# A change to a kernel

A Trainium2 kernel in raw Bass. Each change is traced through the code before it is run; then its result is given, and at the end why.

## The inputs

From the reference program:

~~~python
D_MODEL = 2048
BATCH = 1
SEQ = 256
DEPTH = 2
DEC_BATCH = 8
DEC_SEQ = 1
PAST_LEN = 2048
PAGE_SIZE = 128
N_A_LAYERS = DEPTH // 2
N_B_LAYERS = DEPTH - N_A_LAYERS
RMS_EPS = 1e-6
D_POOL = D_MODEL
POOL_WINDOWS = (2, 4, 8, 16)
N_POOL_GROUPS = len(POOL_WINDOWS)
POOL_GROUP_DIM = D_POOL // N_POOL_GROUPS
POOL_STATE = max(POOL_WINDOWS) - 1
HEAD_DIM = 128
DIL_PATTERNS = ((128, 1), (512, 4), (2048, 16))
N_DIL_GROUPS = len(DIL_PATTERNS)
HEADS_PER_GROUP = D_MODEL // 256
N_KV_HEADS = HEADS_PER_GROUP // 2
KV_DIM = N_KV_HEADS * HEAD_DIM
DIL_BLOCK = 128
MAX_WINDOW = max(w for w, _ in DIL_PATTERNS)
N_MEM = 256
MEM_HEADS = 4
MEM_HEAD_DIM = 128
MEM_DIM = MEM_HEADS * MEM_HEAD_DIM
D_FF = -(-8 * D_MODEL // (3 * 256)) * 256
kernel_name = 'yoco_pool_dilated_mem_decoder_step'
~~~

The reference program's inputs, by name, type and shape:

~~~text
x_prompt: float32 [1, 256, 2048]
x_sample: float32 [8, 1, 2048]
mem_prompt: float32 [1, 256, 2048]
state_pool: float32 [1, 8, 15, 2048]
cache_win_k: float32 [8, 2048, 4, 128]
cache_win_v: float32 [8, 2048, 4, 128]
cache_mem_k: float32 [2, 8, 256, 4, 128]
cache_mem_v: float32 [2, 8, 256, 4, 128]
norm_mix: float32 [2, 2048]
norm_mem_q: float32 [2, 2048]
norm_mem_kv: float32 [2, 2048]
norm_ffn: float32 [2, 2048]
pool_w_in: float32 [1, 2048, 2048]
pool_w_group: float32 [1, 4, 512, 512]
pool_scale: float32 [1, 2048]
pool_w_out: float32 [1, 2048, 2048]
norm_kv: float32 [2048]
w_k_shared: float32 [2048, 512]
w_v_shared: float32 [2048, 512]
dil_w_q: float32 [1, 2048, 3072]
dil_w_o: float32 [1, 1024, 2048]
mem_w_q: float32 [2, 2048, 512]
mem_w_k: float32 [2, 2048, 512]
mem_w_v: float32 [2, 2048, 512]
mem_w_o: float32 [2, 512, 2048]
ffn_w_gate: float32 [2, 2048, 5632]
ffn_w_up: float32 [2, 2048, 5632]
ffn_w_down: float32 [2, 5632, 2048]
norm_final: float32 [2048]
~~~

## The kernel

This version passes the check below. Parts that the changes do not touch are left out, as marked.

~~~python
from contextlib import ExitStack
import numpy as np
import concourse.bass as bass
from concourse import mybir
F32 = mybir.dt.float32
F32R = mybir.dt.float32r
ALU = mybir.AluOpType
ACT = mybir.ActivationFunctionType
AX = mybir.AxisListType
P = 128
D = 2048
DC = D // P
TP = 256
TS = 8
T = TP + TS
FF = 5632
FC = FF // P
MEMD = 512
NH_MEM = 4
KVH = 4
NG = 3
# ... lines 22 to 25 left out
NST = 15
# ... lines 27 to 29 left out
BLK = 2048
# ... lines 31 to 46 left out
N0, G0 = {}, {}
_n = _g = 0
for _name, _nb, _ni in PHASES:
    N0[_name], G0[_name] = _n, _g
# ... lines 51 to 54 left out
for _name, _nb, _ni in PHASES:
    if _nb == 0:
        TURN0[_name] = _t
# ... lines 58 to 64 stand in the diff
for _k, _s in CACHED:
    _c[_s] += 32 if _k == ("state", 0) else 16
    CACHED_LAND[_k] = _c[_s]
H0 = {"p": 0, "z": 8, "m0": 16, "f0": 21, "dil": 43, "m1": 55, "f1": 60}
GEN = {"memkv0": 0, "mix0": 1, "memq0": 2, "ffn0": 3, "kv": 4, "mix1": 5, "memq1": 6, "ffn1": 7}
# ... lines 70 to 76 stand in the diff
XS0 = {"memq0": 0, "ffn0": 16, "kv": 32, "mix1": 48, "memq1": 64, "ffn1": 80}
SIDE = {"xs": 0, "xt": 1, "st": 5, "vt": 7}
SQ0 = {"memq0": 0, "ffn0": 1, "kv": 2, "memq1": 3, "ffn1": 4, "final": 5}
STAT = {"mem": 1, "mix0": 2, "memq0": 3, "ffn0": 4, "kv": 5, "memq1": 6, "ffn1": 7, "final": 8}
def trunk(nc, a, o):
    (y_p, y_s, pool_p, pool_s, wk_p, wv_p, k_s, v_s, mem_k_p, mem_v_p) = o
    ctx = ExitStack()
    with ctx:
        def sb(name, shape, dt=F32):
            return ctx.enter_context(nc.sbuf_tensor(name, shape, dt))
        def sem(name):
            return ctx.enter_context(nc.semaphore(name))
        with nc.sbuf_tensor("whi", [P, NSPLIT, BLK], F32R) as whi:
            pass
        whi_flat = sb("whi_flat", [P, NSPLIT, BLK])
        with nc.sbuf_tensor("wlo", [P, NSPLIT, BLK], F32R) as wlo:
            pass
        raw = sb("raw", [P, NSPLIT, BLK])
        kx = sb("kx", [P, 2 * BLK])
        x = sb("x", [P, DC, T])
        with nc.sbuf_tensor("xs", [P, DC, 2, T], F32R) as xs:
            pass
        xs_flat = sb("xs_flat", [P, DC * 2 * T])
        with nc.sbuf_tensor("hA", [P, 8, 2, T], F32R) as hA:
            pass
        hA_flat = sb("hA_flat", [P, 8 * 2 * T])
        with nc.sbuf_tensor("hB", [P, 8, 2, T], F32R) as hB:
# ... lines 104 to 111 left out
        ident = sb("ident", [P, P])
# ... lines 113 to 116 left out
        ssq = sb("ssq", [P, 2, T])
# ... lines 118 to 123 left out
        qm = att[:, 0:4 * T].rearrange("p (h t) -> p h t", h=NH_MEM)
        NJ = P + 1
        def sample_keys():
            return kx[:, 0:TS * NG * NJ].rearrange("p (g b j) -> p g b j", g=NG, b=TS)
        def sample_values_at(kv, g, b):
            if kv == KVH - 1:
                home, at = xs_flat, 1152 + g * 1024
            elif g == 0:
                home, at = (kx, TS * NG * NJ) if b < TS - 1 else (tmp, 2064 - (TS - 1) * P)
# ... lines 133 to 138 stand in the diff
            home, at = ((kx, 0), (att, 4 * T), (kx, BLK), (hA_flat, 8 * T))[b // 2]
            return home[:, at + (b % 2) * 1024:at + (b % 2 + 1) * 1024].rearrange("p (h j) -> p h j", h=NH_MEM)
        QzD = att[:, 3168:3552].rearrange("p (k g b c) -> p k g b c", k=KVH, g=NG, b=TS)
        QzM = att[:, 3936:4064].rearrange("p (b h c) -> p b h c", b=TS, h=NH_MEM)
# ... lines 143 to 159 left out
        S = tmp[:, 0:1152]
# ... lines 161 to 165 left out
        PTm = tmp[:, 1024:1536].rearrange("p (k t) -> p k t", k=2)
# ... lines 167 to 174 left out
        sq = sb("sq", [P, 2, T])
# ... lines 176 to 180 left out
        acc = ctx.enter_context(nc.psum_tensor("acc", [P, 4, 512], F32))
        ab = ctx.enter_context(nc.psum_tensor("ab", [P, 4, 512], F32))
# ... lines 183 to 187 left out
        acc_free = sem("acc_free")
# ... lines 189 to 191 left out
        h_ready = sem("h_ready")
# ... lines 193 to 196 left out
        sq_ready, sq_added = sem("sq_ready"), sem("sq_added")
        xhi_ready, rows_summed, diag_ready = sem("xhi_ready"), sem("rows_summed"), sem("diag_ready")
        silu_ready = sem("silu_ready")
        zeros_ready = sem("zeros_ready")
        s_ready, s_free = sem("s_ready"), sem("s_free")
        nb_ready, e_ready, p_ready = sem("nb_ready"), sem("e_ready"), sem("p_ready")
# ... lines 203 to 209 stand in the diff
        rows_landed, keys_blocked, keys_stored = sem("rows_landed"), sem("keys_blocked"), sem("keys_stored")
        keys_landed, values_landed, last_values = sem("keys_landed"), sem("values_landed"), sem("last_values")
        y_ready = sem("y_ready")
        y_out = [sem("y_out0"), sem("y_out1")]
        rms_ready = sem("rms_ready")
        y_stored = sem("y_stored")
        stored = [sem("stored0"), sem("stored1")]
# ... lines 217 to 222 stand in the diff
        vrep_in = sem("vrep_in")
        def counter():
            seen = {}
            def following(eng, which):
                seen[which.name] = seen.get(which.name, 0) + 1
                eng.wait_ge(which, seen[which.name])
            return following
        def kcols(w, k0, nk, c0, nco):
            return w[k0 * P:(k0 + nk) * P, c0:c0 + nco].rearrange("(k p) c -> p k c", p=P)
        def pair_block(w, j, i):
            return kcols(w, 8 * i, 8, 256 * j, 256)
        def quad_block(w, i, k0=0):
            return kcols(w, k0, 4, 512 * i, 512)
        def weight_source(n):
# ... lines 237 to 263 left out
            layer, kind, part = int(name[1]), name[2], int(name[3])
# ... lines 265 to 273 left out
        def cached(key, j=0):
            s = CACHED_SLOT[key]
            if key[0] == "mem":
                return hA_flat[:, key[1] * BLK:(key[1] + 1) * BLK]
            if key == ("x", 0):
                return tmp[:, 0:BLK]
            if key == ("x", 1):
                return kv_flat[:, 0:BLK]
            if key == ("x", 2):
                return mKT[0:2 * TS, 0, :, :].rearrange("p h t -> p (h t)")
            if key[0] == "state":
                return (mKT[:, 1, :, :], mV[:, 1, :, :])[j].rearrange("p c k -> p (c k)")
            if key[0][0] == "m":
                home, at = {5: (hA_flat, 8 * T), 9: (kv_flat, 0), 10: (kx, BLK)}.get(s, (xs_flat, s * BLK))
                return home[:, at:at + BLK]
            raise KeyError(key)
        def load_cached(eng, key):
            kind, i = key
            done = cached_in[CACHED_SLOT[key]]
            if kind == "mem":
                eng.dma_start(cached(key), a["mem_prompt"][0, i * P:(i + 1) * P, :]).then_inc(done, 16)
            elif key == ("x", 0):
                eng.dma_start(cached(key), a["x_prompt"][0, 0:P, :]).then_inc(done, 16)
            elif key == ("x", 1):
                eng.dma_start(cached(key), a["x_prompt"][0, P:2 * P, :]).then_inc(done, 16)
            elif kind == "x":
                eng.dma_start(cached(key), a["x_sample"][:, 0, :].rearrange("b (h c) -> (b h) c", h=2)).then_inc(done, 16)
            elif kind == "state":
                rows = a["state_pool"][0].rearrange("b t c -> (b t) c")
                for j in range(2):
                    eng.dma_start(cached(key, j)[0:TS * NST, :], rows[:, 1024 * j:1024 * (j + 1)]).then_inc(done, 16)
            elif kind[0] == "m":
                src = a["cache_mem_k" if kind[1] == "k" else "cache_mem_v"][int(kind[2]), 2 * i:2 * i + 2]
                eng.dma_start(cached(key).rearrange("p (b k c) -> p b k c", b=2, k=2),
                              src.rearrange("b (k p) h d -> p b k (h d)", p=P)).then_inc(done, 16)
        def cached_landed(eng, key):
            eng.wait_ge(cached_in[CACHED_SLOT[key]], CACHED_LAND[key])
        def landed(eng, n, half, more=0):
# ... lines 312 to 318 left out
        def output_item(k):
            c, j = divmod(k, 2)
            rows, dst = (P, raw[:, c, :]) if c < 2 else (TS, att[0:TS, 0:D])
            g = G0["y"] + k
            banks = ab if c == 1 else acc
            at = 2 * j if c == 1 else 2 * (g % 2)
# ... lines 325 to 328 left out
        def _(eng):
# ... lines 330 to 365 left out
            while n < NBLOCKS:
                name = [p for p, nb, _ in PHASES if nb and N0[p] <= n][-1]
                if name in in_loop and n == N0[name]:
                    turns, per = in_loop[name]
                    l, part = int(name[1]), int(name[3])
# ... lines 371 to 388 left out
            for c in range(3):
                dst, src = (y_p[0, c * P:(c + 1) * P, :], raw[:, c, :]) if c < 2 else (y_s[:, 0, :], att[0:TS, 0:D])
                for k in range(2):
                    eng.wait_ge(y_out[k], c + 1)
                    cols = slice(k * 1024, (k + 1) * 1024)
                    eng.dma_start(dst[:, cols], src[:, cols]).then_inc(y_stored, 16)
            eng.wait_ge(y_stored, 16 * 6)
        @block.scalar
        def _(eng):
            at = [0]
            following = counter()
            def hi_half(n, half, more=0):
                landed(eng, n, half, more)
                nc.scalar.activation(half_block(whi, n, half), half_block(raw, n, half), ACT.Copy).then_inc(hi_ready, 1)
# ... lines 403 to 405 left out
            def upto(n):
                while at[0] <= min(n, NBLOCKS - 1):
                    hi(at[0])
                    at[0] += 1
# ... lines 410 to 425 left out
            def side_copy(k, out):
                eng.wait_ge(side_turned, k + 1)
                rows, width = out.shape
                nc.scalar.copy(out, ab[0:rows, 0:2, :].rearrange("p b c -> p (b c)")[:, 0:width]).then_inc(side_free, 1)
            def copy_item(g, out, in_):
                eng.wait_ge(acc_free, g)
                nc.scalar.copy(out, in_).then_inc(acc_free, 1)
            def gain_column(gen, m):
                return GAIN["kv"][0] + m if gen == "kv" else GAIN[gen[:-1]][int(gen[-1])] + m
            def squares(gen, j, g):
                q = SQ0[gen]
                eng.wait_ge(acc_free, g + 1)
                if j > 1 or j and q:
                    eng.wait_ge(sq_added, 8 * q + j - 1)
                nc.scalar.activation((sq if j else ssq)[:, :, :], x[:, 2 * j:2 * j + 2, :], ACT.Square).then_inc(sq_ready, 1)
            def high_tiles(gen, m0, g=None):
                if g is not None:
                    eng.wait_ge(acc_free, g + 1)
                for m in (m0, m0 + 1):
                    c = gain_column(gen, m)
                    nc.scalar.activation(xs[:, m, 0, :], x[:, m, :], ACT.Copy, scale=gains[:, c:c + 1]).then_inc(xs_high, 1)
                if g is not None:
                    squares(gen, m0 // 2, g)
            def high_items(gen, l):
                upto(N0[f"mo{l}"] + 3)
                for i in range(4):
                    for j in range(2):
# ... lines 453 to 471 stand in the diff
                def head_exp(h):
                    s = h % 2
                    softmax_exp([(Pm[:, s, q, :], ab[:, s, q * TP:(q + 1) * TP], 2 * s + q, 4 + 2 * s + q)
# ... lines 475 to 492 stand in the diff
                    def turn(i):
                        hi(n + 2, 4 * i)
                        if part == 0 and isinstance(i, int):
# ... lines 496 to 498 left out
                        eng.wait_ge(acc_free, 2 * i + (g + 1))
# ... lines 500 to 528 left out
            def high_x(gen, m, src, width):
                c = GAIN[gen[:-1]][0 if gen == "memkv0" else int(gen[-1])] + m
                return nc.scalar.activation(xs[:, m, 0, 0:width], src, ACT.Copy, scale=gains[:, c:c + 1]).then_inc(xhi_ready, 1)
            eng.dma_start(ident[:, :], a["c_ident"]).then_inc(ident_in, 16)
# ... lines 533 to 541 left out
            nc.scalar.copy(gains[:, :], ab[:, 0, 0:176]).then_inc(gains_ready, 1)
            at[0] = 1
            eng.wait_ge(gains_ready, 1)
            for m in range(DC):
# ... lines 546 to 549 left out
                if m == 4:
                    eng.wait_ge(acc_free, G0["memload1"] + 1)
                if m == 8:
                    eng.wait_ge(acc_free, G0["memload2"] + 1)
# ... lines 554 to 599 left out
                high_tiles("memq0", 2 * j, G0["wout"] + j)
# ... lines 601 to 673 left out
            for k in range(1, 6, 2):
# ... lines 675 to 677 left out
                rows, dst, src, r = output_item(k)
                nc.scalar.activation(dst, src, ACT.Copy, scale=r).then_inc(y_out[1], 1)
        @block.tensor
        def _(eng):
            mm = nc.tensor.matmul
            following = counter()
# ... lines 684 to 694 left out
            def xtile(k, width=T):
# ... lines 696 to 699 left out
            def xs_wait(gen):
                return lambda k: eng.wait_ge(xs_ready, 16 * GEN[gen] + k + 1)
            def h_wait(base):
                return lambda k: eng.wait_ge(h_ready, base + k // 2 + 1) if k % 2 == 0 else None
            def pair_item(n, g, nb, tile, ready=None, nmore=0, gmore=0, width=T, after_first=None, halves=None):
                item_free(g, gmore)
                for i in range(nb):
                    for k in range(8):
                        if k % 4 == 0:
                            block_ready(n + i, k // 4, nmore)
                        if ready is not None:
                            ready(8 * i + k)
                        for m in range(2):
                            last = products(acc[:, 2 * (g % 2) + m, 0:width], (n + i) % NSPLIT, k * 256 + m * P,
                                            tile(8 * i + k, width), i == k == 0, i == nb - 1 and k == 7)
                        if k % 4 == 3:
                            last.then_inc(half_used, 1)
                            if halves is not None and 2 * i + k // 4 in halves:
                                halves[2 * i + k // 4]()
                    if i == 0 and after_first is not None:
                        after_first()
            def pair_phase(name, items, nb, tile, ready=None, width=T, after_first=None):
                for j in range(items):
                    pair_item(N0[name] + nb * j, G0[name] + j, nb, tile, ready if j == 0 else None, width=width,
                              after_first=after_first if j == 0 else None)
# ... lines 725 to 788 left out
            def statistics(gen):
                q = SQ0[gen]
                eng.wait_ge(sq_added, 8 * (q + 1))
                mm(ab[:, 3, 0:T], ones[:, :], ssq[:, 0, :], start=True, stop=True).then_inc(stat_ready, 1)
            def final_statistics(of, first):
                for c in range(3):
                    tn = P if c < 2 else TS
                    for m in range(2):
                        last = mm(ab[0:tn, 3, 300 + c:301 + c], of[:, m, c * P:c * P + tn], ones[:, 0:1],
                                  start=first and c == m == 0, stop=not first and m == 1, skip_group_check=True)
# ... lines 799 to 810 stand in the diff
                        last = mm(ab[:, h % 2, q * TP:(q + 1) * TP], qm[:, h, q * P:(q + 1) * P], mKT[:, l, h, :],
                                  start=True, stop=True)
                    last.then_inc(s_ready, 1)
                def turn_probabilities(h):
                    following(eng, p_ready)
                    for k in range(2):
# ... lines 817 to 848 stand in the diff
                            last = mm(acc[r:r + NH_MEM, sc + q, 0:TP], QzM[:, b, h, :], KTm(b)[:, h, :],
                                      start=h == 0, stop=h == NH_MEM - 1)
                            if h == NH_MEM - 1:
                                last.then_inc(scored, 1)
                def turn_samples(q):
                    following(eng, p_ready)
                    for k in range(2):
                        last = nc.tensor.transpose(ab[:, q, k * P:(k + 1) * P], PsM[:, q, k * P:(k + 1) * P], ident[:, :])
                    last.then_inc(t_ready, 1)
                def sample_values(q, between=None):
# ... lines 859 to 861 left out
                    for k in range(2):
                        for h in range(NH_MEM):
                            for b in range(4 * q, 4 * q + 4):
                                rows = cached((f"mv{l}", b // 2)).rearrange("p (b k c) -> p b k c", b=2, k=2)
                                r = 32 * (b % 4)
                                last = mm(acc[r:r + NH_MEM, vo + q, 0:P], PTzM[:, k, b, h, :],
                                          rows[:, b % 2, k, h * P:(h + 1) * P], start=k == h == 0, stop=k == 1 and h == NH_MEM - 1)
                                if k == 1 and h == NH_MEM - 1:
                                    last.then_inc(v_used, 1)
                        if k == 0 and between is not None:
                            between()
# ... lines 873 to 896 stand in the diff
                turn_outputs(1)
            hd = H0["dil"]
            def dil_scores(h):
                a_, hh, kv = (h // 2) % 2, h % 2, h // 2
                eng.wait_ge(acc_free, G0["dq"] + 3 * (h // 2) + 3)
# ... lines 902 to 917 left out
            def dil_turn(h):
# ... lines 919 to 921 left out
                elif h:
                    eng.wait_ge(h_ready, hd + h + h // 2)
                for j, c in enumerate((TP, 0, P)):
                    last = nc.tensor.transpose(ab[:, head_bank(h), j * P:(j + 1) * P], Pn[:, c:c + P], ident[:, :])
                last.then_inc(t_ready, 1)
            def dil_out(h):
# ... lines 928 to 930 left out
                mm(ab[:, head_bank(h), P:TP], V[:, 1, v], PT[:, TP:TP + P], start=False, stop=True).then_inc(o_ready, 1)
# ... lines 932 to 942 left out
            def dil_turn_samples(kv):
                following(eng, p_ready)
                if kv < KVH - 1:
                    eng.wait_ge(h_ready, hd + 3 * kv + 2)
                for g in range(NG):
                    last = nc.tensor.transpose(ab[:, sample_bank(kv), g * P:(g + 1) * P], PsD[:, g, 0:P], ident[:, :])
                last.then_inc(t_ready, 1)
            def dil_sample_values(kv):
                following(eng, pt_ready)
                eng.wait_ge(*((values_landed, 64 * (kv + 1)) if kv < KVH - 1 else (last_values, 48)))
                for g in range(NG):
                    for q in range(2):
                        for i in range(4):
                            b = 4 * q + i
                            home, at = sample_values_at(kv, g, b)
# ... lines 958 to 960 left out
            def dil_turn_outputs(kv):
                following(eng, os_ready)
                nc.tensor.transpose(ab[:, sample_bank(kv), P:2 * P], OsD, ident[:, :]).then_inc(t_ready, 1)
            def last_turn(h):
# ... lines 965 to 967 left out
                if h < NH - 1:
                    eng.wait_ge(h_ready, hd + h + h // 2)
# ... lines 970 to 1063 left out
            pair_item(N0["memk0"], G0["memk0"], 2, xtile, width=TP,
                      halves={0: lambda: turn_x_samples(), 1: lambda: turn_x(0), 2: lambda: turn_x(1), 3: lambda: turn_x(2)})
            pair_item(N0["memk0"] + 2, G0["memk0"] + 1, 2, xtile, width=TP,
                      halves={0: lambda: turn_x(3), 1: lambda: turn_state(0), 2: lambda: turn_state(1)})
            value_phase("memv1", htile, lambda k: eng.wait_ge(low_ready, k + 1))
            pair_phase("memk1", 2, 2, htile, width=TP)
            pair_item(N0["win"], G0["win"], 2, xtile, xs_wait("mix0"),
                      after_first=lambda: row_statistics(STAT["mix0"], 2, True))
# ... lines 1072 to 1129 left out
            for k in range(6):
# ... lines 1131 to 1144 left out
                rows, t0 = (P, c * P) if c < 2 else (TS, TP)
                at = 2 * j if c == 1 else 2 * (g % 2)
# ... lines 1147 to 1151 left out
        def _(eng):
            v = nc.vector
            at = [0]
            following = counter()
# ... lines 1156 to 1160 left out
            def upto(n):
                while at[0] <= min(n, NBLOCKS - 1):
                    lo(at[0])
                    at[0] += 1
# ... lines 1165 to 1183 left out
            def split_x(gain, m0, width=T):
                def dst(m, part):
# ... lines 1186 to 1198 left out
            def add_x(g, m0):
                dst = x[:, m0:m0 + 2, :]
# ... lines 1201 to 1267 left out
            def state_turned(j):
                eng.wait_ge(side_turned, SIDE["st"] + j + 1)
                for q in range(2):
                    w = 2 << (2 * j + q)
                    rows = side_columns[:, 4 * q:4 * q + 4, 0:TS * NST].rearrange("p s (b t) -> p s b t", t=NST)
# ... lines 1273 to 1330 left out
            eng.drain()
            for j in range(8):
# ... lines 1333 to 1337 left out
                if j == 4:
                    eng.wait_ge(stored[1], STORED[1])
# ... lines 1340 to 1345 left out
                v.tensor_tensor(usm, b[:, :, TP:T], twice(R[:, TP:T]), ALU.mult).then_inc(acc_free, 1)
                eng.drain()
# ... lines 1348 to 1350 left out
                for i in range(gi + 1):
                    dst, first = (Ta, Tb)[i % 2], 2 * step - 1
                    v.tensor_tensor(dst[:, :, first:UP], src[:, :, first:UP], src[:, :, first - step:UP - step], ALU.add)
                    eng.drain()
# ... lines 1355 to 1358 left out
                eng.drain()
# ... lines 1360 to 1363 left out
                eng.drain()
                split_h(hA if j < 4 else hB, slice(2 * j % 8, 2 * j % 8 + 2), pooled)
                eng.drain()
            for gi in range(4):
                upto(N0["grp"] + gi + 2)
                for j in range(2):
                    block_used(N0["grp"] + gi)
                    eng.wait_ge(acc_free, G0["grp"] + 2 * gi + j + 1)
                    h, t = (hA, 4 * gi + 2 * j) if gi < 2 else (hB, 4 * gi + 2 * j - 8)
                    split_h(h, slice(t, t + 2), zF[:, 2 * gi + j])
            eng.drain()
            v.transpose(ut_rows, kv_flat[:, 1024:1536]).then_inc(rows_staged, 1)
            for j in range(8):
                n = N0["wout"] + 2 * j
                upto(n + 3)
                block_used(n + 1)
                add_x(G0["wout"] + j, 2 * j)
# ... lines 1381 to 1386 stand in the diff
                eng.drain()
                for i, (_, c, _) in enumerate(parts):
                    last = v.tensor_scalar(small[:, c:c + 1], small[:, c + 8:c + 9], -SCALE, None, ALU.mult)
                    if i == len(parts) - 1:
                        last.then_inc(nb_ready, 1)
            def inverses(c, n=2):
                following(eng, e_ready)
                v.reciprocal(small[:, c + 12:c + 12 + n], small[:, c + 4:c + 4 + n])
                eng.drain()
            def head_out(h, src):
                v.tensor_copy(hA[:, h, 0, 0:TP], src)
                eng.drain()
                v.tensor_tensor(hA[:, h, 1, 0:TP], src, hA[:, h, 0, 0:TP].bitcast(F32), ALU.subtract).then_inc(h_ready, 1)
            def samples_out(bank, heads, q):
                src = bank.rearrange("p (m r) -> p r m", r=32)[:, 0:heads, :]
                dst = [hA[:, 0:heads, part, TP + 4 * q:TP + 4 * q + 4] for part in range(2)]
                v.tensor_copy(dst[0], src)
                eng.drain()
                return v.tensor_tensor(dst[1], src, dst[0].bitcast(F32), ALU.subtract)
            def mem_attention(l):
                g = G0[f"mq{l}"]
                n = N0[f"mq{l}"]
                mo = N0[f"mo{l}"]
                def queries(j):
                    block_used(n + 2 * j + 1)
                    v.tensor_tensor(qm[:, 2 * j:2 * j + 2, :], banks(g + j), twice(R[:, :]), ALU.mult).then_inc(acc_free, 1)
                def head_max(h):
                    following(eng, s_ready)
                    maxima([(ab[:, h % 2, q * TP:(q + 1) * TP], 2 * (h % 2) + q, AX.X) for q in range(2)])
                def head_probabilities(h):
                    s = h % 2
                    inverses(2 * s)
# ... lines 1419 to 1430 stand in the diff
                def samples_probabilities(q):
                    inverses(16 + q, 1)
                    v.tensor_scalar(PsM[:, q, :], PsM[:, q, :], small[:, 28 + q:29 + q], None, ALU.mult).then_inc(p_ready, 1)
                def samples_turned(q):
                    following(eng, t_ready)
                    cols = ab[:, q, 0:2 * P].rearrange("p (k m r) -> p k m r", k=2, r=32)
                    dst = PTzM.rearrange("p k b h c -> p k b (h c)")
                    for k in range(2):
                        last = v.tensor_copy(dst[:, k, 4 * q:4 * q + 4, 0:16:NH_MEM + 1], cols[:, k, :, 0:NH_MEM])
                    last.then_inc(pt_ready, 1)
                def samples_rows(q):
                    eng.wait_ge(v_used, VU0[f"m{l}"] + 4 * q + 4)
                    v.tensor_copy(Os[:, q, :], acc[:, 2 * ((g + 1) % 2) + q, 0:P]).then_inc(os_ready, 1)
                eng.wait_ge(stored[0], STORED[2 if l == 0 else 4])
                eng.wait_ge(stored[1], STORED[3 if l == 0 else 5])
                upto(n + 2)
                rms(STAT[f"memq{l}"])
# ... lines 1448 to 1451 left out
                upto(mo)
                head_max(0)
                head_max(1)
# ... lines 1455 to 1481 stand in the diff
                samples_rows(1)
                following(eng, t_ready)
                samples_out(ab[:, 1, TP:TP + P], NH_MEM, 1).then_inc(h_ready, 1)
                upto(mo + 2)
# ... lines 1486 to 1498 left out
            def ffn(l, gen):
                for part in range(3):
                    n, g, turns = N0[f"f{l}g{part}"], G0[f"f{l}g{part}"], PARTS[part] // 2
                    e0 = 22 * l + sum(PARTS[:part]) // 2
                    def turn(i, h, t):
# ... lines 1504 to 1509 left out
                        v.tensor_tensor(gateF, banks(g), twice(R[:, :]), ALU.mult).then_inc(acc_free, 1)
# ... lines 1511 to 1514 left out
                        eng.drain()
                        block_used(n + 3, 4 * i)
                        v.tensor_tensor(upF, banks(g + 1), siluF, ALU.mult).then_inc(acc_free, 1)
# ... lines 1518 to 1525 stand in the diff
                    if part == 0:
                        turn(0, hA, slice(0, 2))
                        first = 1
                    with eng.Fori(first, 4) as i:
                        turn(i, hA, bass.ds(2 * i, 2))
                    with eng.Fori(4, turns) as i:
                        turn(i, hB, bass.ds(2 * i - 8, 2))
                    if part < 2:
                        nd, gd = N0[f"f{l}d{part}"], G0[f"f{l}d{part}"]
                        with eng.Fori(0, 4) as i:
                            for j in range(2):
# ... lines 1537 to 1539 left out
                                dst = x[:, bass.ds(4 * i + 2 * j, 2), :]
                                v.tensor_tensor(dst, banks(gd + j), dst, ALU.add).then_inc(acc_free, 1)
                        eng.drain()
# ... lines 1543 to 1560 left out
            for j in range(2):
# ... lines 1562 to 1566 left out
                v.tensor_tensor(KT[:, 2 * j:2 * j + 2, :], banks(G0["ksh"] + j), twice(R[:, :]), ALU.mult).then_inc(acc_free, 1)
            eng.drain()
# ... lines 1569 to 1571 left out
            for j in range(2):
# ... lines 1573 to 1580 left out
                v.tensor_tensor(VT[:, 2 * j:2 * j + 2, :], banks(G0["vsh"] + j), twice(R[:, :]), ALU.mult).then_inc(acc_free, 1)
# ... lines 1582 to 1584 left out
            eng.wait_ge(stored[0], STORED[4])
            eng.wait_ge(stored[1], STORED[5])
            v.memset(QzD, 0.0)
            v.memset(PTzD, 0.0)
            eng.drain()
            def dil_masked(h):
# ... lines 1591 to 1595 left out
                v.tensor_tensor(S0, ab[:, 2, 0:384].rearrange("p (g j) -> p g j", g=NG), mask[:, :, P:2 * P], ALU.add).then_inc(s_free, 1)
                eng.drain()
# ... lines 1598 to 1641 left out
            def dil_samples_out(kv, bank=3):
                following(eng, t_ready)
                src = ab[:, bank, P:2 * P].rearrange("p (i q h) -> p q h i", q=16, h=2)[:, 0:2]
                dst = [hA[:, 2 * kv:2 * kv + 2, part, TP:T].rearrange("p h (q i) -> p q h i", q=2) for part in range(2)]
# ... lines 1646 to 1673 left out
            for hp in range(4):
                for j in range(6):
                    n, g = N0["dq"] + 6 * hp + j, G0["dq"] + 3 * hp + j // 2
                    upto(n + 2)
                    if j % 2:
                        block_used(n)
                        dst = qd[:, hp % 2, j // 2]
# ... lines 1681 to 1697 left out
            def last_finish(h):
                eng.wait_ge(last_high, h - 5)
                v.tensor_tensor(hA[:, h, 1, 0:TP], ab[:, 1 if h == NH - 1 else 3, 0:TP], hA[:, h, 0, 0:TP].bitcast(F32),
                                ALU.subtract).then_inc(h_ready, 1)
# ... lines 1702 to 1740 left out
            for k in range(0, 6, 2):
                eng.wait_ge(turned, TURN0["y"] + k + 1)
                rows, dst, src, r = output_item(k)
                v.tensor_scalar(dst, src, r, None, ALU.mult).then_inc(y_out[0], 1)
        @block.gpsimd
        def _(eng):
            gp = nc.gpsimd
            def add_squares(gen):
                q = SQ0[gen]
                for j in range(1, 7 if gen == "final" else 8):
                    eng.wait_ge(sq_ready, 8 * q + j + 1)
                    gp.tensor_tensor(ssq[:, :, :], ssq[:, :, :], sq[:, :, :], ALU.add).then_inc(sq_added, 1)
                    eng.drain()
                if gen != "final":
                    gp.tensor_tensor(ssq[:, 0, :], ssq[:, 0, :], ssq[:, 1, :], ALU.add).then_inc(sq_added, 1)
# ... lines 1756 to 1777 stand in the diff
                for j in range(4):
                    eng.dma_start(dst[:, :, 32 * j:32 * j + 32].rearrange("(b t) h d -> t h b d", t=32),
                                  quadrant(rows, j).rearrange("t (h b d) -> t h b d", h=4, d=32)).then_inc(done, 16)
            for j, name in enumerate(("norm_mem_kv", "norm_mix", "norm_mem_q", "norm_ffn")):
                eng.dma_start(gain_rows[32 * j:32 * (j + 1), 0:P], a[name].rearrange("l (m p) -> (l m) p", p=P)).then_inc(gains_in2, 16)
            for l in range(2):
                eng.wait_ge(rows_staged, l + 1)
                store_keys(mem_k_p[l, 0], (stage_u, stage2)[l], stored[l])
                eng.dma_start(mem_v_p[l, 0].rearrange("(c p) h d -> p c (h d)", p=P), mV[:, l, :, :]).then_inc(out_done, 16)
            eng.wait_ge(rows_staged, 3)
            for j in range(4):
                src = [quadrant(ut_rows, j, r, n).rearrange("t (m d) -> t m d", d=32) for r, n in ((0, NST), (NST, TS))]
                dst = [rows.rearrange("t (m d) -> t m d", d=P)[:, :, 32 * j:32 * j + 32]
                       for rows in (pool_p[0, 0], pool_s[0, :, NST - 1, :])]
# ... lines 1792 to 1809 stand in the diff
            def load_keys(kv):
                for g in range(NG):
                    src = k_turned[g * MEMD + kv * P:g * MEMD + (kv + 1) * P, :].rearrange("p (b j) -> p b j", j=P)
                    eng.dma_start(sample_keys()[:, g, :, 0:P], src).then_inc(keys_landed, 16)
            def load_values(kv):
                for g, d in enumerate(DILS):
                    src = a["cache_win_v"][:, PAST - WIN_KEYS * d:PAST, kv, :].rearrange("b (p q) d -> p q b d", q=d)[:, 0]
                    for b0, b1 in ((0, TS - 1), (TS - 1, TS)) if g == 0 and kv < KVH - 1 else ((0, TS),):
# ... lines 1818 to 1824 stand in the diff
            add_squares("kv")
            eng.wait_ge(rows_staged, 4)
            store_keys(wk_p[0], stage, stored[0])
            eng.wait_ge(rows_staged, 5)
            for j in range(4):
                eng.dma_start(k_s[:, 0, :, 32 * j:32 * j + 32],
                              quadrant(stage2, j, 32 - TS, TS)[:, 0:KVH * 32].rearrange("b (h d) -> b h d", h=KVH)).then_inc(stored[1], 16)
# ... lines 1832 to 1836 left out
            for b in range(TS):
                r = 32 * (b % 4) + 2 * (b // 4)
                src = v_s[b, 0].rearrange("(o k) d -> o (k d)", o=1).to_broadcast([2, MEMD])
                eng.dma_start(Vrep[r:r + 2, :], src).then_inc(vrep_in, 16)
            for kv in range(KVH - 1):
                eng.wait_ge(scored, SC0["dil"] + 4 * kv + 4)
                load_keys(kv + 1)
                if kv < KVH - 2:
                    eng.wait_ge(v_used, VU0["dil"] + 4 * kv + 4)
# ... lines 1846 to 1852 stand in the diff
            add_squares("final")
            eng.wait_ge(out_done, 16 * 4)
            eng.wait_ge(stored[0], STORED[4])
            eng.wait_ge(stored[1], STORED[5])
            eng.wait_ge(vs_done, 16)
_INS = ["x_prompt", "x_sample", "mem_prompt", "state_pool", "cache_win_k", "cache_win_v", "cache_mem_k", "cache_mem_v",
# ... lines 1859 to 1885 left out
~~~

## The check

Each version is built for the chip and then run in the instruction-level simulator with its race detector on. The run must end, and the outputs must be finite and agree with the reference within bounds. A version can fail by a data race, a semaphore race, a deadlock, NaN or inf, wrong values, a read of memory that it has not written, or a refusal by the build. The simulator fills memory that was never written with NaN and refuses most reads of bytes that still belong to an earlier tile.

## Change 1, to the kernel above

~~~diff
--- before.py
+++ after.py
@@ -58,7 +58,6 @@
         _t += _ni
 CACHED = [(("mem", 0), 7), (("mem", 1), 8), (("x", 0), 11), (("x", 1), 12), (("x", 2), 13), (("state", 0), 14)]
 for _l in range(2):
-    CACHED += [((f"mk{_l}", i), s) for i, s in enumerate((9, 10, 5, 9))]
     CACHED += [((f"mv{_l}", i), s) for i, s in enumerate((0, 1, 2, 3))]
 CACHED_SLOT = dict(CACHED)
 CACHED_LAND, _c = {}, [0] * 15
@@ -70,7 +69,6 @@
 E0 = {"m0": 0, "dil": NH_MEM + 2, "m1": NH_MEM + 2 + NH + KVH}
 SC0 = {"m0": 0, "dil": TS, "m1": TS + 4 * KVH}
 VU0 = {"m0": 0, "dil": TS, "m1": TS + 4 * KVH}
-KT0 = {"m0": 0, "m1": TS}
 STORED = [64, 64, 128, 128, 192, 192]
 GAINS_IN = 16 * 7
 XHI = {"memkv0": 0, "mix0": 1}
@@ -133,6 +131,8 @@
             else:
                 home, at = ((mKT[:, 0].rearrange("p h t -> p (h t)"), mV[:, 0].rearrange("p c k -> p (c k)"))[g - 1], 0)
             return home, at + b * P
+        memory_rows_in, memory_rows_turned = kx[:, 0:BLK], kx[:, BLK:2 * BLK]
+        m_turned = nc.dram_tensor("m_turned", (2 * 4 * BLK, P), F32, kind="Internal").ap()
         rows_in, rows_turned = kx[:, 0:NG * MEMD], kx[:, NG * MEMD:2 * NG * MEMD]
         k_turned = nc.dram_tensor("k_turned", (NG * MEMD, TS * P), F32, kind="Internal").ap()
         def KTm(b):
@@ -203,7 +203,7 @@
         t_ready, pt_ready = sem("t_ready"), sem("pt_ready")
         o_ready, os_ready = sem("o_ready"), sem("os_ready")
         scored = sem("scored")
-        kt_ready, kt_free = sem("kt_ready"), sem("kt_free")
+        memory_keys_in = [sem(f"memory_keys_in{i}") for i in range(4)]
         qz_ready = sem("qz_ready")
         v_used = sem("v_used")
         cached_in = [sem(f"cached_in{i}") for i in range(15)]
@@ -217,6 +217,8 @@
         out_done = sem("out_done")
         side_turned, side_free = sem("side_turned"), sem("side_free")
         vs_done = sem("vs_done")
+        heads_turned, heads_copied, heads_out, heads_high = (sem("heads_turned"), sem("heads_copied"), sem("heads_out"),
+                                                             sem("heads_high"))
         inverse_ready, scales_ready = sem("inverse_ready"), sem("scales_ready")
         last_turned, last_copied, last_out, last_high = sem("last_turned"), sem("last_copied"), sem("last_out"), sem("last_high")
         rows_staged = sem("rows_staged")
@@ -453,19 +455,10 @@
                         high_tiles(gen, 4 * i + 2 * j, G0[f"mo{l}"] + 2 * i + j)
                     if i:
                         upto(N0[f"mo{l}"] + min(i + 3, 5))
-            def memory_keys_turned(l, b):
-                eng.wait_ge(kt_ready, KT0[f"m{l}"] + b + 1)
-                src = ab[:, 0:2, :] if b < 4 else acc[:, 2 * (G0[f"mq{l}"] % 2):2 * (G0[f"mq{l}"] % 2) + 2, :]
-                nc.scalar.copy(KTm(b).rearrange("p h j -> p (h j)"), src.rearrange("p b c -> p (b c)")).then_inc(kt_free, 1)
             def memory_queries(l):
-                n = N0[f"mq{l}"]
-                memory_keys_turned(l, 0)
-                upto(n + 2)
-                memory_keys_turned(l, 1)
+                upto(N0[f"mq{l}"] + 2)
                 root(STAT[f"memq{l}"])
-                upto(n + 3)
-                memory_keys_turned(l, 2)
-                memory_keys_turned(l, 3)
+                upto(N0[f"mq{l}"] + 3)
             def mem_attention(l):
                 mo = N0[f"mo{l}"]
                 sc = 2 * (G0[f"mq{l}"] % 2)
@@ -475,18 +468,30 @@
                                  for q in range(2)])
                 def samples_exp(q):
                     softmax_exp([(PsM[:, q, :], acc[:, sc + q, 0:TP], 16 + q, 20 + q)])
+                def head_copied(h):
+                    eng.wait_ge(heads_turned, 4 * l + h + 1)
+                    nc.scalar.copy(PTm[:, :, :].rearrange("p k t -> p (k t)"), ab[:, 2, :]).then_inc(heads_copied, 1)
+                def head_high(h):
+                    eng.wait_ge(heads_out, 4 * l + h + 1)
+                    src = acc[:, 2 * ((G0[f"mq{l}"] + 1) % 2) + 1, 0:TP] if h % 2 else ab[:, 3, 0:TP]
+                    nc.scalar.activation(hA[:, h, 0, 0:TP], src, ACT.Copy).then_inc(heads_high, 1)
                 upto(mo)
                 head_exp(0)
                 head_exp(1)
-                memory_keys_turned(l, 4)
+                head_copied(0)
                 upto(mo + 1)
-                for b in range(5, TS):
-                    memory_keys_turned(l, b)
+                head_copied(1)
+                head_high(0)
                 head_exp(2)
                 head_exp(3)
-                upto(mo + 2)
+                head_high(1)
+                head_copied(2)
                 samples_exp(0)
                 samples_exp(1)
+                head_copied(3)
+                head_high(2)
+                head_high(3)
+                upto(mo + 2)
             def ffn(l):
                 for part in range(3):
                     n, g, turns = N0[f"f{l}g{part}"], G0[f"f{l}g{part}"], PARTS[part] // 2
@@ -799,12 +804,10 @@
                 return last
             def mem_attention(l):
                 n, g = N0[f"mq{l}"], G0[f"mq{l}"]
-                h0, k0 = H0[f"m{l}"], KT0[f"m{l}"]
+                h0 = H0[f"m{l}"]
                 sc, vo = 2 * (g % 2), 2 * ((g + 1) % 2)
                 def scores(h):
                     eng.wait_ge(acc_free, g + h // 2 + 1)
-                    if h == 0:
-                        eng.wait_ge(kt_free, k0 + 4)
                     if h >= 2:
                         eng.wait_ge(e_ready, E0[f"m{l}"] + h - 1)
                     for q in range(2):
@@ -817,32 +820,19 @@
                         for q in range(2):
                             last = nc.tensor.transpose(ab[:, 2, k * TP + q * P:k * TP + (q + 1) * P],
                                                        Pm[:, h % 2, q, k * P:(k + 1) * P], ident[:, :])
-                    last.then_inc(t_ready, 1)
+                    last.then_inc(heads_turned, 1)
                 def weigh(h):
-                    following(eng, pt_ready)
+                    eng.wait_ge(heads_copied, 4 * l + h + 1)
                     if h >= 2:
                         eng.wait_ge(h_ready, h0 + h - 1)
                     out = acc[:, vo + 1, 0:TP] if h % 2 else ab[:, 3, 0:TP]
                     for k in range(2):
                         last = mm(out, mV[:, l, k, h * P:(h + 1) * P], PTm[:, k, :], start=k == 0, stop=k == 1)
-                    last.then_inc(o_ready, 1)
-                def turn_keys(b):
-                    key = (f"mk{l}", b // 2)
-                    cached_landed(eng, key)
-                    if b == 4:
-                        eng.wait_ge(acc_free, g + 1)
-                    elif b:
-                        eng.wait_ge(kt_free, k0 + b)
-                    rows = cached(key).rearrange("p (b k c) -> p b k c", b=2, k=2)
-                    for h in range(NH_MEM):
-                        for k in range(2):
-                            j = 2 * h + k
-                            dst = (ab[:, j // 4] if b < 4 else acc[:, sc + j // 4])[:, (j % 4) * P:(j % 4 + 1) * P]
-                            last = nc.tensor.transpose(dst, rows[:, b % 2, k, h * P:(h + 1) * P], ident[:, :])
-                    last.then_inc(kt_ready, 1)
+                    last.then_inc(heads_out, 1)
                 def sample_scores(q):
                     eng.wait_ge(qz_ready, l + 1)
-                    eng.wait_ge(kt_free, k0 + TS)
+                    for i in (2 * q, 2 * q + 1):
+                        eng.wait_ge(memory_keys_in[i], 64 * (l + 1))
                     for h in range(NH_MEM):
                         for b in range(4 * q, 4 * q + 4):
                             r = 32 * (b % 4)
@@ -873,24 +863,21 @@
                 def turn_outputs(q):
                     following(eng, os_ready)
                     nc.tensor.transpose(ab[:, q, TP:TP + P], Os[:, q, :], ident[:, :]).then_inc(t_ready, 1)
-                pair_item(n, g, 2, xtile, xs_wait(f"memq{l}"), after_first=lambda: statistics(f"memq{l}"),
-                          halves={b: lambda b=b: turn_keys(b) for b in range(4)})
+                pair_item(n, g, 2, xtile, xs_wait(f"memq{l}"), after_first=lambda: statistics(f"memq{l}"))
                 pair_item(n + 2, g + 1, 2, xtile,
-                          halves={0: lambda: (scores(0), scores(1)), 1: lambda: turn_keys(4),
-                                  2: lambda: (turn_probabilities(0), turn_keys(5)), 3: lambda: turn_keys(6)})
+                          halves={0: lambda: (scores(0), scores(1)), 2: lambda: turn_probabilities(0)})
                 weigh(0)
-                turn_keys(7)
                 turn_probabilities(1)
                 scores(2)
                 scores(3)
                 sample_scores(0)
                 weigh(1)
+                sample_scores(1)
                 turn_probabilities(2)
-                sample_scores(1)
                 weigh(2)
                 turn_probabilities(3)
+                weigh(3)
                 turn_samples(0)
-                weigh(3)
                 turn_samples(1)
                 sample_values(0)
                 sample_values(1, lambda: turn_outputs(0))
@@ -1381,6 +1368,9 @@
                 if j < 7:
                     upto(n + 4)
                 low_tiles("memq0", 2 * j)
+                if j % 2 == 0:
+                    eng.wait_ge(rows_landed, 8 * j + 16)
+                    v.transpose(memory_rows_turned, memory_rows_in).then_inc(keys_blocked, 1)
             def maxima(parts):
                 for in_, c, ax in parts:
                     v.tensor_reduce(small[:, c + 8:c + 9], in_, ax, ALU.max)
@@ -1419,12 +1409,10 @@
                     for q in range(2):
                         last = v.tensor_scalar(Pm[:, s, q, :], Pm[:, s, q, :], small[:, 12 + 2 * s + q:13 + 2 * s + q], None, ALU.mult)
                     last.then_inc(p_ready, 1)
-                def head_turned():
-                    following(eng, t_ready)
-                    v.tensor_copy(PTm[:, :, :].rearrange("p k t -> p (k t)"), ab[:, 2, :]).then_inc(pt_ready, 1)
                 def head_finish(h):
-                    following(eng, o_ready)
-                    head_out(h, acc[:, 2 * ((g + 1) % 2) + 1, 0:TP] if h % 2 else ab[:, 3, 0:TP])
+                    eng.wait_ge(heads_high, 4 * l + h + 1)
+                    src = acc[:, 2 * ((g + 1) % 2) + 1, 0:TP] if h % 2 else ab[:, 3, 0:TP]
+                    v.tensor_tensor(hA[:, h, 1, 0:TP], src, hA[:, h, 0, 0:TP].bitcast(F32), ALU.subtract).then_inc(h_ready, 1)
                 def samples_max(q):
                     eng.wait_ge(scored, SC0[f"m{l}"] + 4 * q + 4)
                     maxima([(acc[:, 2 * (g % 2) + q, 0:TP], 16 + q, AX.X)])
@@ -1455,27 +1443,23 @@
                 head_probabilities(0)
                 head_probabilities(1)
                 upto(mo + 1)
-                head_turned()
                 queries(1)
                 eng.drain()
                 v.tensor_copy(QzM.rearrange("p b h c -> p (h c) b")[:, 0:16:NH_MEM + 1, :], qm[:, :, TP:T]).then_inc(qz_ready, 1)
                 head_finish(0)
-                head_turned()
                 head_max(2)
                 head_max(3)
                 head_probabilities(2)
+                head_finish(1)
                 head_probabilities(3)
                 samples_max(0)
-                head_finish(1)
-                head_turned()
+                samples_max(1)
                 samples_probabilities(0)
-                samples_max(1)
-                head_turned()
+                samples_probabilities(1)
                 samples_turned(0)
-                samples_probabilities(1)
                 head_finish(2)
+                samples_turned(1)
                 head_finish(3)
-                samples_turned(1)
                 samples_rows(0)
                 following(eng, t_ready)
                 samples_out(ab[:, 0, TP:TP + P], NH_MEM, 0)
@@ -1518,8 +1502,11 @@
                         eng.drain()
                         split_h(h, t, upF)
                         eng.drain()
+                        if l == 0 and part == 0 and h is hB:
+                            eng.wait_ge(rows_landed, 16 * i + 16)
+                            v.transpose(memory_rows_turned, memory_rows_in).then_inc(keys_blocked, 1)
                         if l == 0 and part == 1:
-                            eng.wait_ge(rows_landed, 48 * i + 48)
+                            eng.wait_ge(rows_landed, 48 * i + 48 + 128)
                             v.transpose(rows_turned, rows_in).then_inc(keys_blocked, 1)
                     upto(n + 1)
                     first = 0
@@ -1756,22 +1743,31 @@
                     eng.drain()
             def taken(g):
                 eng.wait_ge(acc_free, g + 1)
+            def turn_memory_rows(l, i):
+                count = 4 * l + i
+                if count:
+                    eng.wait_ge(keys_stored, 64 * count)
+                src = a["cache_mem_k"][l, 2 * i:2 * i + 2]
+                eng.dma_start(memory_rows_in.rearrange("p (b k c) -> p b k c", b=2, k=2),
+                              src.rearrange("b (k p) h d -> p b k (h d)", p=P)).then_inc(rows_landed, 16)
+            def store_memory_rows(l, i):
+                eng.wait_ge(keys_blocked, 4 * l + i + 1)
+                rows = m_turned[(4 * l + i) * BLK:(4 * l + i + 1) * BLK, :].rearrange("(x t) (j s) -> t j x s", t=32, s=32)
+                for j in range(4):
+                    eng.dma_start(rows[:, j], quadrant(memory_rows_turned, j).rearrange("t (x s) -> t x s", s=32)).then_inc(keys_stored, 16)
+            def load_memory_keys(l, i):
+                for b in (2 * i, 2 * i + 1):
+                    for k in range(2):
+                        at = (4 * l + i) * BLK + (2 * (b % 2) + k) * MEMD
+                        eng.dma_start(KTm(b)[:, :, k * P:(k + 1) * P],
+                                      m_turned[at:at + MEMD, :].rearrange("(h d) j -> d h j", d=P)).then_inc(memory_keys_in[i], 16)
             def load_memory_rows(l):
                 eng.wait_ge(half_used, 2 * N0[f"mq{l}"])
-                load_cached(eng, (f"mk{l}", 2))
-                eng.wait_ge(kt_ready, KT0[f"m{l}"] + 2)
-                load_cached(eng, (f"mk{l}", 3))
+                for i in (3,) if l else (1, 2, 3):
+                    load_memory_keys(l, i)
                 eng.wait_ge(half_used, 2 * (N0[f"mq{l}"] + 4))
                 for i in (0, 2):
                     load_cached(eng, (f"mv{l}", i))
-            def load_first_keys(l):
-                if l == 0:
-                    eng.wait_ge(stored[0], STORED[2])
-                    eng.wait_ge(stored[1], STORED[3])
-                else:
-                    eng.wait_ge(h_ready, H0["m1"])
-                for i in range(2):
-                    load_cached(eng, (f"mk{l}", i))
             def quadrant(rows, j, first=0, n=32):
                 return rows[32 * j + first:32 * j + first + n, :]
             def store_keys(dst, rows, done):
@@ -1792,18 +1788,32 @@
                 for k in range(2):
                     eng.dma_start(dst[k], src[k]).then_inc(stored[j % 2], 16)
             eng.dma_start(pool_s[0, :, 0:NST - 1, :], a["state_pool"][0, :, 1:NST, :]).then_inc(out_done, 16)
-            load_first_keys(0)
-            add_squares("memq0")
+            turn_memory_rows(0, 0)
+            for j in range(8):
+                if j:
+                    eng.wait_ge(sq_ready, j + 1)
+                    gp.tensor_tensor(ssq[:, :, :], ssq[:, :, :], sq[:, :, :], ALU.add).then_inc(sq_added, 1)
+                    eng.drain()
+                if j % 2 == 0:
+                    store_memory_rows(0, j // 2)
+                    if j < 6:
+                        turn_memory_rows(0, j // 2 + 1)
+            gp.tensor_tensor(ssq[:, 0, :], ssq[:, 0, :], ssq[:, 1, :], ALU.add).then_inc(sq_added, 1)
+            eng.drain()
+            eng.wait_ge(keys_stored, 64 * 4)
+            load_memory_keys(0, 0)
             load_memory_rows(0)
             add_squares("ffn0")
+            for i in range(4):
+                turn_memory_rows(1, i)
+                store_memory_rows(1, i)
             def natural_rows(of, g, cols, b):
                 return of[b, PAST - WIN_KEYS * DILS[g]:PAST].rearrange("(p q) h d -> p q (h d)", q=DILS[g])[:, 0, cols]
             for b in range(TS):
-                if b:
-                    eng.wait_ge(keys_stored, 64 * b)
+                eng.wait_ge(keys_stored, 64 * (8 + b))
                 for g in range(NG):
                     eng.dma_start(rows_in[:, g * MEMD:(g + 1) * MEMD], natural_rows(a["cache_win_k"], g, slice(0, MEMD), b)).then_inc(rows_landed, 16)
-                eng.wait_ge(keys_blocked, b + 1)
+                eng.wait_ge(keys_blocked, 8 + b + 1)
                 for j in range(4):
                     dst = k_turned.rearrange("(x t) (b j s) -> t b j x s", t=32, j=4, s=32)[:, b, j]
                     eng.dma_start(dst, quadrant(rows_turned, j).rearrange("t (x s) -> t x s", s=32)).then_inc(keys_stored, 16)
@@ -1818,7 +1828,7 @@
                         home, at = sample_values_at(kv, g, b0)
                         eng.dma_start(home[:, at:at + (b1 - b0) * P].rearrange("p (b d) -> p b d", d=P),
                                       src[:, b0:b1]).then_inc(values_landed if kv < KVH - 1 else last_values, 16)
-            eng.wait_ge(keys_stored, 64 * TS)
+            eng.wait_ge(keys_stored, 64 * (8 + TS))
             load_keys(0)
             eng.wait_ge(out_done, 16 * 3)
             load_values(0)
@@ -1846,7 +1856,9 @@
                 else:
                     eng.wait_ge(half_used, 2 * (N0["doa"] - 1))
                 load_values(kv + 1)
-            load_first_keys(1)
+            eng.wait_ge(h_ready, H0["m1"])
+            for i in range(3):
+                load_memory_keys(1, i)
             add_squares("memq1")
             load_memory_rows(1)
             add_squares("ffn1")
~~~

### Trace

1. The hunks, in order.
 - CACHED loses the `mk` rows; KT0 goes.
 - New `memory_rows_in/turned` in kx 0:2048 and 2048:4096; new DRAM `m_turned`.
 - `kt_ready/kt_free` are replaced by `memory_keys_in[4]`; `heads_turned/copied/out/high` are new.
 - Scalar: key copies removed; `head_copied` (ab bank 2 to PTm) and `head_high` (ab bank 3 or acc bank vo+1 to hA) added.
 - Tensor: `turn_keys` removed; sample scores wait on `memory_keys_in`; call order changed.
 - Vector: block transposes in wout and in ffn0 part 0; `head_turned` removed; `head_finish` writes only the low half; order changed.
 - GpSimd: rows in, store, key loads; `keys_stored` and `rows_landed` counts shifted.

2. Does the DRAM round trip give KTm its layout? The transpose works in 32x32 blocks, as the Trainium skill's VectorE page states. So `turned[32j+t, 32x+s]` is `in[32j+s, 32x+t]`. The store puts it at row 32x+t, column 32j+s, which is a full transpose. Input column b*1024+k*512+h*128+d becomes that row. The load starts at `(2*(b%2)+k)*MEMD` and reads `(h d) j -> d h j` into key columns k*128 onward. For i=3, b=7, k=1, l=1 the start is 7*2048+1536=15872, and 512 rows end at 16384, the tensor's size. The layout holds.

3. Do the counts agree? Layer 0 lands 16, 32, 48, 64, and vector waits `8*j+16` for j=0,2,4,6: the same numbers. Layer 1 lands 80 to 128; vector waits `16*i+16` for i=4 to 7: 80, 96, 112, 128, if part 0 has eight turns. PARTS is left out. The window rows then wait 176 at i=0 and 512 at i=7, which are 128+48(i+1). `keys_stored` rises by 64 per block, so 64*(8+b) and finally 1024 match. Each key home receives four DMAs, 64, matching `64*(l+1)`.

4. Can a transpose overwrite rows still being stored? `turn_memory_rows` waits `keys_stored` 64*count before its load, and the next transpose waits that load. Both kx halves are ordered by that chain. The first key load in layer 0 waits 256, so kx is free for it.

5. The removed `load_first_keys(0)` carried `stored[0]` and `stored[1]` at 128. Does a new DMA write `ut_rows` before its store finishes? Its home is in left-out lines. The new writes go to kx, att 1056:3104 and hA_flat 2112:4160; the printed lines leave this open, and no verdict is rested on it.

6. Later key loads. i=3 targets hA tiles 4 to 7 and waits `half_used` at 2*N0 of the mq phase, so earlier matmuls reading hA are finished. Layer 1's first three wait `h_ready` H0["m1"]=55, after all twelve dilated increments. The dilated readers of kx, sample keys and early values, are behind those increments.

7. PTm and ab bank 2. Scalar `head_copied(1)` waits `heads_turned` 2. That increment comes from a tensor transpose issued after `weigh(0)`, and matmuls complete in program order by the skill's TensorE page. So PTm is no longer being read. `turn_probabilities(1)` follows `weigh(0)`, which waited `heads_copied` 1, so bank 2 has been drained.

8. Do the engines wait in a circle? Tensor: weigh 0, turn 1, scores 2 and 3, samples 0, weigh 1, samples 1, turn 2, weigh 2, turn 3, weigh 3. Scalar: copy 0, copy 1, high 0, exp 2 and 3, high 1, copy 2, sample exps, copy 3, high 2, high 3. Vector: finish 0, max 2 and 3, probabilities 2, finish 1, probabilities 3, sample maxima. Copy 2 needs turn 2, which needs probabilities 2, which needs exp 2: met. Weigh 3 needs copy 3, behind sample exps that need `scored`: already issued. No cycle appears.

9. Reuse of output banks between heads. `weigh(2)` rewrites ab bank 3 and waits `h_ready` h0+1, after `head_finish(0)`. `weigh(3)` rewrites acc bank vo+1 and waits h0+2, after `head_finish(1)`. Both close.

10. Who writes acc bank vo+1 after `weigh(3)`? `sample_values(1)` does: `acc[r:r + NH_MEM, vo + q, 0:P]` with q=1, first at k=0 and before its `between` callback. `weigh(3)` put head 3's output in `acc[:, vo + 1, 0:TP]`. For m0 and m1 this is the same bank, with columns 0:128 and quadrant rows r=0,32,64,96 shared. What holds the write until both readers finish?

11. The old vector order was `head_finish(3)` and then `samples_turned(1)`. The latter increments `pt_ready`, so the second sample value item could start only after head 3 was read. The new order is `head_finish(2)`, `samples_turned(1)`, `head_finish(3)`. `samples_turned(1)` waits only `t_ready` from `turn_samples(1)`. Tensor can take its `pt_ready` while `head_finish(3)` is still ahead on vector, waiting on `heads_high` 4*l+4.

12. Does another edge cover it? The scalar read is `head_high(3)` after `heads_out`; its increment goes to vector alone. Tensor after `weigh(3)` has `turn_samples(0)`, `turn_samples(1)`, then sample values. The transposes wait `p_ready`, which vector raises before `head_finish(2)`. `turn_outputs(0)` waits `os_ready`, whose increment in `samples_rows(0)` follows `head_finish(3)`, but it runs as the callback after k=0 matmuls of item 1 have already written the bank. Lines 859 to 861 at the head of `sample_values` are left out; no printed line shows a `h_ready` wait there, and the mv rows' landing waits would not order these reads.

13. Consequence: the tensor write at columns 0:128 is unordered with the scalar copy and the vector subtraction of head 3. The skill's PSUM page calls overlap of two engines in one bank and quadrant a collision, and head 3 may also be overwritten. Both layers contain it.

14. Weighing: the counts, layout and wait graph hold. The moved `samples_turned(1)` removes the guard on acc bank vo+1, and a race detector sees the missing edge whatever the timing. The `ut_rows` question remains open, and would be the same kind of failure. The forecast is a data race in the layer 0 memory attention.

Verdict before the run: it fails with a data race (chance of passing: 14 in 100).

### Result

The version failed with a data race.

~~~text
PsumBankConflict: PSUM bank conflict (core 0): PE WRITE(acc) and the earlier Activation READ(acc) both use PSUM bank 3, partitions 0-31, and nothing orders them: the earlier instruction is Activation instruction #241 and engine PE is only synchronized with Activation instructions through #240.
Prior Instruction I-1717 : ACT Activation wait:S[heads_out]>=4 out=[dt.float32r@hA_set+1584:[[4224, 128], [1, 256]]] in=[dt.float32@acc_set+1536:[[2048, 128], [1, 256]], 0, 1, 0] func=ActivationFunctionType.Copy  update:S[heads_high]++1
Current Instruction I-5731 :  PE Matmult wait:S[cached_in3]>=16 out=[dt.float32@acc_set+1536:[[2048, 4], [1, 128]]] in=[dt.float32@xs_flat_set+4096:[[8448, 128], [1, 128]], dt.float32@tmp_set+1872:[[2360, 128], [1, 4]]] start_tensor_calc=True stop_tensor_calc=False tile_size=(128, 32) tile_position=(0, 0) 
~~~

## Trying a fix

Steps 10 to 13 found this fault. Activation's `heads_out`>=4 read is `head_high(3)` of layer 0; PE's write to `acc` bank 3, partitions 0-31, is `sample_values(1)`. The repair can keep `samples_turned(1)`, which raises `pt_ready`, behind `head_finish(3)`, which waits on `heads_high`.

~~~diff
--- before.py
+++ after.py
@@ -1459,6 +1459,6 @@
                 samples_turned(0)
                 head_finish(2)
+                head_finish(3)
                 samples_turned(1)
-                head_finish(3)
                 samples_rows(0)
                 following(eng, t_ready)
~~~

The second `pt_ready` now follows the scalar read and vector subtract of head 3 in both layers; the left-out head of `sample_values` likely waits on it. No circle arises: `weigh(3)` is issued before both sample transposes and needs only `h_ready` of head 1 and copy 3. No count or address moves. Risk remains in later phases which the first fault hid, mainly layer 1 key loads and left-out semaphore users. Chance of passing: 86 in 100.

The patched version passed the check.

The run confirms the repair in both layers in the simulator; the patched version was not run on a chip. The patch cures the fault by a real ordering edge, and gives up turning the second sample group ahead of head 3's subtraction. That the head of `sample_values` waits for `pt_ready` was guessed at left-out lines. A tensor wait for `h_ready` at `h0 + 4` just before `sample_values(1, ...)` would be another place.

## Why change 1 failed

Two engines in one PSUM bank and quadrant must be ordered by a semaphore, as the Trainium skill's PSUM page states; it says that an overlap raises `PSUM_COLLISION` and gives readers mostly wrong data. A write ahead of the reads would also replace part of head 3. Before the change, `head_finish(3)` stood ahead of `samples_turned(1)`, and vector was the only reader of that output.

The trace in hindsight. The forecast was right, and by the true cause. Steps 10 to 12 decided it and hold. Step 12 rested partly on the left-out head of `sample_values`; the run showed that no wait there covers the scalar read. Step 3 left PARTS open and step 5 the home of `ut_rows`. The patched version keeps both, so in the simulator neither fails; for the chip this is not run. Step 13's claim about layer 1 was not run separately.

To carry over. When a PSUM bank gains a reader on another engine, or the calls on a queue that raises a guard are reordered, list every later tensor write to that bank and check that its waits, taken together, order it after every reader has finished.
